# One transformer layer step: retention, differential and cross attention, gated feed-forward

A Trainium2 kernel in Tile, and a series of changes to it. Each change is traced through the code, then its result is given.

The kernel runs a layer over 512 prompt tokens and 64 sample tokens in phases: retention and differential attention, cross attention over a memory, then a gated feed-forward. In the weight products TensorE multiplies operands split into high and low `F32R` parts into PSUM, ScalarE and VectorE evacuate and normalise, and DRAM tiles such as `kvd`, `mixd` and `fd` carry data between phases. In the cross phase `cross_sample`, `cross_prompt`, `mem_block` and `fill` alternate; each `state_update` adds a key-value product to a decayed state block and stores it in `o["rets"]`. Buffers come from tagged pools: the activation slots `ac0` to `ac31` have one buffer each and are handed out by `slot`, `ct` and `rt`. Tile derives the semaphores from tile accesses, and a tile takes its slot at its first write, after the earlier tile in that slot is released.

## The inputs

The reference program's inputs, by name, type and shape:

~~~text
x_prompt: float32 [1, 512, 2048]
x_sample: float32 [8, 8, 2048]
cache_k: float32 [1, 80, 128, 8, 128]
cache_v: float32 [1, 80, 128, 8, 128]
state_ret: float32 [1, 8, 8, 128, 128]
cache_mem_k: float32 [1, 8, 256, 4, 128]
cache_mem_v: float32 [1, 8, 256, 4, 128]
page_table: int32 [8, 8]
mem_prompt: float32 [1, 256, 2048]
rel_bias: float32 [32, 8]
norm_pre_mix: float32 [1, 2048]
norm_post_mix: float32 [1, 2048]
norm_pre_x: float32 [1, 2048]
norm_post_x: float32 [1, 2048]
norm_pre_ffn: float32 [1, 2048]
norm_post_ffn: float32 [1, 2048]
norm_mem: float32 [1, 2048]
w_in: float32 [1, 2048, 7168]
w_out: float32 [1, 2048, 2048]
ret_gn: float32 [1, 1024]
diff_gn: float32 [1, 1024]
lam_q1: float32 [1, 64]
lam_k1: float32 [1, 64]
lam_q2: float32 [1, 64]
lam_k2: float32 [1, 64]
w_xq: float32 [1, 2048, 512]
w_xk: float32 [1, 2048, 512]
w_xv: float32 [1, 2048, 512]
w_xo: float32 [1, 512, 2048]
w_gate: float32 [1, 2048, 5632]
w_up: float32 [1, 2048, 5632]
w_down: float32 [1, 5632, 2048]
~~~

## The kernel

This version passes the check below. Parts that the changes do not touch are left out, as marked.

~~~python
import math
from contextlib import ExitStack
from types import SimpleNamespace
import numpy as np
import concourse.bacc as bacc
import concourse.bass as bass
import concourse.tile as tile
from concourse import mybir
from concourse._compat import with_exitstack
from concourse.bass_utils import run_bass_kernel_spmd
from concourse.masks import make_identity
F32 = mybir.dt.float32
F32R = mybir.dt.float32r
I32 = mybir.dt.int32
U32 = mybir.dt.uint32
AF = mybir.ActivationFunctionType
ALU = mybir.AluOpType
AX = mybir.AxisListType
PSUM = bass.MemoryType.PSUM
DRAM = bass.MemoryType.DRAM
P = 128
D = 2048
KT = D // P
TP, NB, TS = 512, 8, 8
NS = NB * TS
T = TP + NS
HN = T // 2
PAST = 1024
NPG = PAST // P
NPHYS = 80
NMEM = 256
XH = 4
DFF = 5632
FT = DFF // P
NFC = 5
EPS = 1e-6
LAM_INIT = 0.8 - 0.6 * math.exp(-0.3 * 0)
NEG = -1e30
BW = 640
GPM, GQM, GPX, GQX, GPF, GQF, GMEM, GRET, GDIF = 0, 16, 32, 48, 64, 80, 96, 112, 120
@with_exitstack
def step_kernel(ctx: ExitStack, tc: tile.TileContext, a: dict, o: dict):
    nc = tc.nc
    V, S, G, TE, SY = nc.vector, nc.scalar, nc.gpsimd, nc.tensor, nc.sync
    def act(out, in_, func, **kw):
        S.activation(out, in_, func, **kw)
    cp = ctx.enter_context(tc.tile_pool(name="cp", bufs=1))
    wp = ctx.enter_context(tc.tile_pool(name="wp", bufs=2))
    tg = ctx.enter_context(tc.tile_pool(name="tg", bufs=5))
    ap_ = ctx.enter_context(tc.tile_pool(name="acts", bufs=1))
    dp = ctx.enter_context(tc.tile_pool(name="dp", bufs=1, space=DRAM))
    ident = cp.tile([P, P], F32, name="ident")
    make_identity(nc, ident)
    ones = cp.tile([P, P], F32, name="ones")
    G.memset(ones, 1.0)
    epst = cp.tile([P, 1], F32, name="epst")
    G.memset(epst, EPS)
    gains = cp.tile([P, 128], F32, name="gains")
    SY.dma_start(gains, a["gains"])
    mixd = dp.tile([KT, P, T], F32, name="mixd")
    x1d = dp.tile([KT, P, T], F32, name="x1d")
    x2d = dp.tile([KT, P, T], F32, name="x2d")
    fd = dp.tile([FT, P, T], F32, name="fd")
    def bank(name):
        return pa.tile([P, 512], F32, tag="a", name=name)
    def t576(name):
        return tg.tile([P, T], F32, tag="t576", name=name)
    def halves(t):
        return t.rearrange("p (h n) -> p h n", h=2)
    def wraw(src, name, n=1024):
        raw = wp.tile([P, 1024], F32, tag="wraw", name=f"wr_{name}", bufs=3)
        SY.dma_start(raw[:, :n], src.rearrange("p a b -> p (a b)") if len(src.shape) == 3 else src)
        return raw[:, :n]
    def wsplit(raw, name, n=1024):
        hi = wp.tile([P, 1024], F32R, tag="whi", name=f"wh_{name}")[:, :n]
        act(hi, raw, AF.Copy)
        lo = wp.tile([P, 1024], F32R, tag="wlo", name=f"wl_{name}")[:, :n]
        V.tensor_tensor(lo, raw, hi.bitcast(F32), ALU.subtract)
        r = "p (k c) -> p k c"
        return hi.rearrange(r, c=P), lo.rearrange(r, c=P)
    def wload(src, name, n=1024):
        return wsplit(wraw(src, name, n), name, n)
# ... lines 83 to 89 left out
    def xhalves(hi, lo):
        return (hi[:, :HN], lo[:, :HN]), (hi[:, HN:], lo[:, HN:])
    def mm3(outs, w, x, start, stop):
        whi, wlo = w
        for i, (ws, xi) in enumerate(((whi, 0), (whi, 1), (wlo, 0))):
            for po, h in outs:
                TE.matmul(po, ws, x[h][xi], start=start and i == 0, stop=stop and i == 2)
    def dpair(name):
        t = pd.tile([P, 2, 512], F32, tag="d", name=name)
        outs = [(t[:, 0, :HN], 0), (t[:, 1, :HN], 1)]
        return outs, [(t[:, :, :HN], halves)]
    def apair(name, bk=None):
        t0, t1 = (bk or bank)(name + "a"), (bk or bank)(name + "b")
        outs = [(t0[:, :HN], 0), (t1[:, :HN], 1)]
        return outs, [(t0[:, :HN], lambda t: t[:, :HN]), (t1[:, :HN], lambda t: t[:, HN:T])]
# ... lines 105 to 136 left out
    def raw_evac(dst, parts, eng=0):
        for i, (ps, vw) in enumerate(parts):
            if i % 2 < eng:
                V.tensor_copy(vw(dst), ps)
            else:
                act(vw(dst), ps, AF.Copy)
    def bcast_rstd(accs, out, n, width, tag, bk=None, dve=True):
        accs = accs if isinstance(accs, list) else [accs]
        bk = bk or bank
        cw = next(c for c in (128, 96, 64) if width % c == 0)
        nch = width // cw
        pr = bk(f"{tag}_pr")
        for i in range(nch):
            for j, acc in enumerate(accs):
                TE.matmul(
                    pr[:cw, i : i + 1],
                    acc[:, i * cw : (i + 1) * cw],
                    ones[:, 0:1],
                    start=j == 0,
                    stop=j == len(accs) - 1,
                )
        r = cp.tile([P, 8], F32, tag="rsm", name=f"{tag}_r", bufs=2)
        act(r[:cw, :nch], pr[:cw, :nch], AF.Sqrt, scale=1.0 / n, bias=epst[:cw])
        V.reciprocal(r[:cw, :nch], r[:cw, :nch])
        if dve:
            V.tensor_tensor(
                out[:cw].rearrange("p (c j) -> p c j", j=cw),
                ident[:cw, :cw].unsqueeze(1).to_broadcast([cw, nch, cw]),
                r[:cw, :nch].unsqueeze(2).to_broadcast([cw, nch, cw]),
                ALU.mult,
            )
        else:
            for i in range(nch):
                act(out[:cw, i * cw : (i + 1) * cw], ident[:cw, :cw], AF.Copy, scale=r[:cw, i : i + 1])
        nh = (width + 511) // 512
        w = width // nh
        pbs = [bk(f"{tag}_ps{i}") for i in range(nh)]
        for i in range(nh):
            TE.matmul(pbs[i][:, :w], ones[:cw], out[:cw, i * w : (i + 1) * w], start=True, stop=True)
        for i in range(nh):
            o_ = out[:, i * w : (i + 1) * w]
            if i == nh - 1 and dve:
                V.tensor_copy(o_, pbs[i][:, :w])
            else:
                act(o_, pbs[i][:, :w], AF.Copy)
    SL = [f"ac{i}" for i in range(32)] + [f"sx{i}" for i in range(24)]
    spool = {}
    def slot(i, name, dtype=F32):
        pool = ap_ if i < 32 else spool["s2"]
        return pool.tile([P, T], dtype, tag=SL[i], name=name)
    acts = [None] * KT
    def new_act(k, nm):
        hi, lo = slot(k, f"{nm}h{k}", F32R), slot(16 + k, f"{nm}l{k}", F32R)
        acts[k] = xhalves(hi, lo)
        return hi, lo
    NAT = list(range(KT))
    def opslot(op, st):
        return op * 8 + st
    O11, O2H, O2L, OAH, OAL, OBH, OBL = range(7)
    O21, OT2, OT1, OT3, OT4, O22 = range(1, 7)
    SO = [k for st in range(8) for k in (st, st + 8)]
    def hl(t):
        return t[:, :HN], t[:, HN:]
    def strassen_env(fp, fbank):
# ... lines 201 to 204 left out
        def w2(name):
            return fp.tile([P, 1024], F32, tag="wraw2", name=name, bufs=3)
# ... lines 207 to 213 left out
        def put_x(k, y, gain):
# ... lines 215 to 218 left out
            if k < 8:
# ... lines 220 to 222 left out
                p1 = hl(fp.tile([P, T], F32R, tag="b12", name=f"b12_{st}", bufs=2))
# ... lines 224 to 227 left out
        def build_t(st):
            b11, b12 = xgs[st][:, :HN], xgs[st][:, HN:]
            b21, b22 = xgs[st + 8][:, :HN], xgs[st + 8][:, HN:]
            ta = fp.tile([P, T], F32, tag="tt", name=f"ta{st}", bufs=2)
            tb = fp.tile([P, T], F32, tag="tt", name=f"tb{st}", bufs=2)
# ... lines 233 to 238 left out
        def wsplit3(raw, name):
# ... lines 240 to 243 left out
            hi = fp.tile([P, 1024], F32R, tag="whi3", name=f"wh_{name}")
            act(hi, raw, AF.Copy)
            lo = fp.tile([P, 1024], F32R, tag="wlo3", name=f"wl_{name}")
# ... lines 247 to 249 left out
        def strassen(b0, b1, nm):
            def raw2(name, src=None):
                t = w2(f"w2_{name}")
                if src is not None:
                    SY.dma_start(t, src.rearrange("p a b -> p (a b)"))
                return t
            X, Y, Z = fbank(f"X{nm}"), fbank(f"Y{nm}"), fbank(f"Z{nm}")
# ... lines 257 to 267 left out
            def ctmp(name):
                return fp.tile([P, HN], F32, tag="ctmp", name=f"{name}{nm}", bufs=4)
# ... lines 270 to 299 left out
    with ExitStack() as pha:
        cA = pha.enter_context(tc.tile_pool(name="cA", bufs=1))
        rstd = cA.tile([P, T], F32, name="rstd")
        qd = dp.tile([8, P, T], F32, name="qd")
        gd = dp.tile([8, P, T], F32, name="gd")
        rawd = dp.tile([7, P, T], F32, name="rawd")
        kdec = cA.tile([P, 16], F32, name="kdec")
        kvd = dp.tile([NS, 8, 2 * P], F32, name="kvd")
        ph1 = pha.enter_context(ExitStack())
        spool["s2"] = ph1.enter_context(tc.tile_pool(name="s2a", bufs=1))
        fa = ph1.enter_context(tc.tile_pool(name="fa", bufs=1))
        pf1 = ph1.enter_context(tc.tile_pool(name="pf1", bufs=8, space=PSUM))
        def fb1(name):
            return pf1.tile([P, 512], F32, tag="f", name=name)
        e1 = strassen_env(fa, fb1)
        acc = fa.tile([P, T], F32, name="acc0")
# ... lines 316 to 339 left out
        lamv = cA.tile([64, 4], F32, name="lamv")
        SY.dma_start(lamv, a["lam"])
        lamp = cA.tile([64, 2], F32, name="lamp")
# ... lines 343 to 345 left out
        lame = cA.tile([P, 2], F32, name="lame")
        act(lame, lps[:, :2], AF.Exp)
        ncoef = cA.tile([P, 2], F32, name="ncoef")
# ... lines 349 to 351 left out
        dgn = cA.tile([P, 8], F32, name="dgn")
# ... lines 353 to 357 left out
        io = cA.tile([P, 1], I32, name="io")
        G.iota(io, pattern=[[0, 1]], base=0, channel_multiplier=1)
        iof = cA.tile([P, 1], F32, name="iof")
        V.tensor_copy(iof, io)
        idx = cA.tile([P, NB * NPG], U32, name="idx")
        V.tensor_scalar(idx, ptf, float(P), iof, ALU.mult, ALU.add)
        rb33 = cA.tile([33, 8], F32, name="rb33")
# ... lines 365 to 368 left out
        biasd = [dp.tile([P, BW], F32, name=f"biasd{h}") for h in range(8)]
        br8d = dp.tile([8, BW], F32, name="br8d")
# ... lines 371 to 380 left out
        rb4 = cA.tile([P, 8], F32, name="rb4")
        SY.dma_start(rb4, a["rel_bias4"])
        msel = cA.tile([P, 2, 16], F32, name="msel")
        SY.dma_start(msel, a["msel"])
        newm = cA.tile([P, 8], F32, name="newm")
# ... lines 386 to 388 left out
        selc = cA.tile([P, 64], F32, name="selc")
        V.scalar_tensor_tensor(selc, selp[:, 64:128], ncoef[:, 1:2], selp[:, 0:64], ALU.mult, ALU.add)
        SY.dma_start(kdec, a["kdec"])
        RAW = {0: 0, 8: 1, 16: 2, 4: 3, 5: 4, 6: 5, 7: 6}
        def gate_out(h, t):
            V.tensor_tensor(t, t, rstd, ALU.mult)
            act(t, t, AF.Silu)
            S.dma_start(gd[h], t)
# ... lines 397 to 422 left out
        pda = pha.enter_context(tc.tile_pool(name="pda", bufs=3, space=PSUM))
        paa = pha.enter_context(tc.tile_pool(name="paa", bufs=3, space=PSUM))
        pua = pha.enter_context(tc.tile_pool(name="pua", bufs=1, space=PSUM))
        pra = pha.enter_context(tc.tile_pool(name="pra", bufs=1, space=PSUM))
        def bank_a(name):
            return paa.tile([P, 512], F32, tag="a", name=name)
        def rbank(name):
            return pra.tile([P, 512], F32, tag="r", name=name)
        def half_block(src, xs, evac, name, order=NAT):
            ps = [None, None]
            ws = []
            for c in range(2):
                ws = wload(src[order[8 * c] // 8], f"{name}_{c}")
                for h in range(2):
                    if c == 0:
                        ps[h] = pda.tile([P, 512], F32, tag="d", name=f"{name}_{h}")
# ... lines 439 to 443 left out
        tA = pha.enter_context(tc.tile_pool(name="tA", bufs=2))
        def t512(name):
            return tA.tile([P, 512], F32, tag="t512", name=name, bufs=6)
        def r512(name):
            return tA.tile([P, 512], F32, tag="r512", name=name, bufs=4)
        def rsmall(name, w=2):
            return tA.tile([P, 8], F32, tag="smallr", name=name, bufs=2)[:, :w]
        def small(name, w=2):
            return tA.tile([P, 8], F32, tag="small", name=name, bufs=8)[:, :w]
        def kvt(name, w=1024):
            return tA.tile([P, 1024], F32, tag="kv", name=name, bufs=4)[:, :w]
# ... lines 455 to 461 left out
        qts = tA.tile([P, 8, NS], F32, name="qts", bufs=1)
        kts = tA.tile([P, 8, NS], F32, name="kts", bufs=1)
        vts = tA.tile([NS, 8, P], F32, name="vts", bufs=1)
        msb = tA.tile([P, 8, NS], F32, name="msb", bufs=1)
        def evac_mul(dst, parts, src):
            for ps, vw in parts:
                V.tensor_tensor(vw(dst), ps, vw(src), ALU.mult)
# ... lines 469 to 479 left out
        def load_bias(h):
            tb = t512(f"tb{h}")
            d = biasd[h]
            SY.dma_start(tb, bass.AP(tensor=d.tensor, offset=d.offset + 127, ap=[[BW - 1, P], [1, 512]]))
            return tb
        def prep_sample_bias():
            near = tA.tile([P, 512], F32, name="near", bufs=1)
            wt = tA.tile([P, 120], F32, name="wt", bufs=1)
            G.memset(wt, NEG)
            p0, p1 = bank_a("sb0"), bank_a("sb1")
            for i in range(2):
                ohs = kvt(f"ohs{i}", 520)
                SY.dma_start(ohs, a["oh_s"][i])
                lt = tA.tile([P, 8, 16], F32, tag="lt", name=f"lt{i}", bufs=1)
# ... lines 494 to 505 left out
        def norm_rows(on, src, ss):
            act(ss, ss, AF.Sqrt, scale=1.0 / P, bias=epst)
            V.reciprocal(ss, ss)
            V.tensor_tensor(
                on.rearrange("p (c v) -> p c v", c=4),
                src.rearrange("p (c v) -> p c v", c=4),
                ss.unsqueeze(2).to_broadcast([P, 4, P]),
                ALU.mult,
            )
        def to_cols(on, nm, bk=None):
            pt = (bk or bank_a)(f"nt_{nm}")
            for i in range(4):
                TE.transpose(pt[:, i * P : (i + 1) * P], on[:, i * P : (i + 1) * P], ident)
            return pt
        def norm_store(on, ss, dst, gcol, nm):
            norm_rows(on, on, ss)
            pt = to_cols(on, nm)
            om = t512(f"om_{nm}")
            act(om, pt, AF.Copy, scale=gcol)
            S.dma_start(dst, om)
        def diff_prompt(h):
            q, k, v = (tA.tile([P, TP], F32, tag=f"p{c}", name=f"p{c}{h}", bufs=1) for c in "qkv")
# ... lines 528 to 539 left out
            for qb in range(4):
                nk = P * (qb + 1)
                mx, nmx, sm, cf = (small(f"{n}{h}_{qb}") for n in ("mx", "nm", "sm", "cf"))
                pr = []
                for m in range(2):
# ... lines 545 to 551 left out
                    pr.append(st)
                V.tensor_scalar(nmx, mx, -1.0, None, ALU.mult)
                for m in range(2):
                    act(
                        pr[m][:, :nk], pr[m][:, :nk], AF.Exp, bias=nmx[:, m : m + 1], accum_out=sm[:, m : m + 1]
                    )
                V.reciprocal(cf, sm)
                V.tensor_tensor(cf, cf, ncoef, ALU.mult)
                V.tensor_scalar(pr[0][:, :nk], pr[0][:, :nk], cf[:, 0:1], None, ALU.mult)
# ... lines 561 to 574 left out
                sq = tA.tile([P, P], F32, tag="ssq", name=f"sq{h}_{qb}", bufs=1)
                act(sq, po[:, :P], AF.Square, accum_out=ss[:, qb : qb + 1])
            norm_store(on, ss, mixd[8 + h][:, :TP], dgn[:, h : h + 1], f"d{h}")
        def kv_load(src, pg, name):
            t = kvt(name)
            G.indirect_dma_start(t, None, src, bass.IndirectOffsetOnAxis(ap=idx[:, pg : pg + 1], axis=0))
            return t
        def sbank(name):
            return pua.tile([P, 512], F32, tag="u", name=name)
        def ssmall(name, w=2):
            return tA.tile([P, 8], F32, tag="smallu", name=name, bufs=8)[:, :w]
        def sample_unit(b):
            nm = f"u{b}"
            near, wt = sbias
            pr = tA.tile([P, PAST + NS], F32, tag="sp", name=f"p{nm}", bufs=1)
            mx = ssmall(f"mx{nm}", 3)
            qz = tA.tile([P, 4, 48], F32, tag="qz", name=f"qz{nm}", bufs=2)
            G.memset(qz, 0.0)
# ... lines 593 to 596 left out
            def qcols(h):
                return qz[:, h // 2, 16 * (h % 2) : 16 * (h % 2) + 32]
            for c in range(2):
                ps = sbank(f"s{nm}_{c}")
                for c2 in range(4):
                    kc = kv_load(a["ck"], b * NPG + 4 * c + c2, f"k{nm}_{c}_{c2}")
                    for e in range(2):
                        for hp in range(4):
# ... lines 605 to 612 left out
                            )
                bias = near[:, 0:1].to_broadcast([P, 512]) if c == 0 else near
                V.tensor_tensor_reduce(
                    pr[:, c * 512 : (c + 1) * 512], ps, bias, 1.0, -3e38, ALU.add, ALU.max, mx[:, c : c + 1]
# ... lines 617 to 636 left out
                ALU.max,
                mx[:, 2:3],
            )
            nmx, sm, cs = ssmall(f"nm{nm}", 1), ssmall(f"sm{nm}", 1), tA.tile([P, 64], F32, tag="cs", name=f"cs{nm}", bufs=1)
            V.tensor_reduce(nmx, mx, AX.X, ALU.max, negate=True)
            act(pr, pr, AF.Exp, bias=nmx, accum_out=sm)
            V.reciprocal(sm, sm)
            V.tensor_scalar(cs, selc, sm, None, ALU.mult)
            pt = sbank(f"at{nm}")
            ptn = sbank(f"atn{nm}")
            for i in range(8):
                TE.matmul(pt[:, i * 64 : (i + 1) * 64], pr[:, i * P : (i + 1) * P], cs, start=True, stop=True)
            TE.matmul(ptn[:NS, :64], pr[:, PAST:], cs, start=True, stop=True)
            at = tA.tile([P, 9 * 64 + 24], F32, tag="sat", name=f"at{nm}", bufs=1)
            G.memset(at[:, 512:], 0.0)
# ... lines 652 to 668 left out
            sq = tA.tile([P, P], F32, tag="ssq2", name=f"sq{nm}", bufs=1)
            rs = ssmall(f"rs{nm}", 2)
            for e in range(2):
                act(sq, po[:, e * P : (e + 1) * P], AF.Square, accum_out=rs[:, e : e + 1])
            act(rs, rs, AF.Sqrt, scale=1.0 / P, bias=epst)
            V.reciprocal(rs, rs)
            ob = tA.tile([P, 2, P], F32, tag="ob", name=f"ob{nm}", bufs=1)
            V.tensor_tensor(
                ob,
                po[:, : 2 * P].rearrange("p (b v) -> p b v", b=2),
                rs.unsqueeze(2).to_broadcast([P, 2, P]),
                ALU.mult,
            )
# ... lines 682 to 684 left out
            for e in range(2):
                V.tensor_tensor(
                    msb[:, e::2, b * 8 : b * 8 + 8],
                    pt2[:, e * P : (e + 1) * P].rearrange("p (h t) -> p h t", h=4)[:, :, 8 * e : 8 * e + 8],
                    dgn[:, e::2].unsqueeze(2).to_broadcast([P, 4, 8]),
                    ALU.mult,
                )
            if b == NB - 1:
                for h in range(8):
                    S.dma_start(mixd[8 + h][:, TP:], msb[:, h, :])
        NGA = 5
        omd = dp.tile([7 - NGA, P, T], F32, name="omd")
        rot = [None, None]
        scz = tA.tile([NS, NB, 32], F32, name="scz", bufs=1)
        G.memset(scz, 0.0)
        def prep_ret():
            rt = tA.tile([P, 2 * T], F32, name="rot", bufs=1)
            rot[0], rot[1] = rt[:, :T], rt[:, T:]
            SY.dma_start(rot[0], a["rotc"])
            SY.dma_start(rot[1], a["rots"])
# ... lines 705 to 715 left out
        def ret_dense(h):
            q = tA.tile([P, T], F32, tag="q", name=f"rq{h}")
            k = tA.tile([P, T], F32, tag="k", name=f"rk{h}")
            v = tA.tile([P, T], F32, tag="v", name=f"rv{h}", bufs=1)
# ... lines 720 to 730 left out
        def ret_head(h, q, k, v):
            gam = 1.0 - 2.0 ** (-5.0 - h)
            cd, g8 = gam**128, gam**8
            rc = tA.tile([P, 384], F32, tag="rc", name=f"rc{h}", bufs=1)
            SY.dma_start(rc, a["retc"][h])
            s0 = tA.tile([P, NB, P], F32, tag="s0", name=f"s0_{h}", bufs=1)
            SY.dma_start(s0, a["state"][h])
            pk, pv = rbank(f"rkn{h}"), rbank(f"rvn{h}")
            for i in range(4):
# ... lines 740 to 743 left out
            act(vn, pv, AF.Copy)
            pss = rbank(f"rsn{h}")
            TE.transpose(pss[:NS, 0:P], k[:, TP:], ident)
            TE.transpose(pss[:NS, P : 2 * P], v[:, TP:], ident)
            TE.matmul(pss[:NS, 256:320], k[:, TP:], q[:, TP:], start=True, stop=True)
            kvs = tA.tile([NS, 2 * P], F32, tag="kvs", name=f"kvs{h}", bufs=2)
            kns, vns = kvs[:, :P], kvs[:, P:]
            V.tensor_scalar(kns, pss[:NS, 0:P], kdec[:NS, 8 + h : 9 + h], None, ALU.mult)
            V.tensor_copy(vns, pss[:NS, P : 2 * P])
            S.dma_start(kvd[:, h, :], kvs)
            V.tensor_tensor(
                scz[:, :, 24:32],
                pss[:NS, 256:320].rearrange("p (b t) -> p b t", b=NB),
                rc[:NS, 256:320].rearrange("p (b t) -> p b t", b=NB),
                ALU.mult,
            )
            pc = rbank(f"rsc{h}")
            for i in range(4):
                cs = slice(i * P, (i + 1) * P)
                TE.matmul(pc[:, cs], k[:, cs], q[:, cs], start=True, stop=True)
            sc = r512(f"rsc{h}")
            V.tensor_tensor(
                sc.rearrange("p (c j) -> p c j", c=4),
                pc.rearrange("p (c j) -> p c j", c=4),
                rc[:, 0:128].unsqueeze(1).to_broadcast([P, 4, P]),
                ALU.mult,
            )
            qd = t576(f"qd{h}")
            G.tensor_tensor(
                qd[:, :TP].rearrange("p (c j) -> p c j", c=4),
                q[:, :TP].rearrange("p (c j) -> p c j", c=4),
                rc[:, 128:256].unsqueeze(1).to_broadcast([P, 4, P]),
                ALU.mult,
            )
            G.tensor_tensor(qd[:, TP:], q[:, TP:], rc[:, 320:384], ALU.mult)
            pst = rbank(f"rst{h}")
            for i in range(4):
                cs = slice(i * P, (i + 1) * P)
                TE.matmul(pst[:, cs], kn[:, cs], vn[:, cs], start=True, stop=True)
            st = r512(f"rst{h}")
            V.tensor_copy(st[:, 0:P], pst[:, 0:P])
# ... lines 785 to 795 left out
            for i in range(4):
                cs = slice(i * P, (i + 1) * P)
                TE.matmul(po[:, cs], sc[:, cs], vn[:, cs], start=True, stop=i == 0)
                if i > 0:
                    TE.matmul(po[:, cs], qd[:, cs], st[:, (i - 1) * P : i * P], start=False, stop=True)
            ss = rsmall(f"rss{h}", 4)
            on = r512(f"ron{h}")
            for i in range(4):
                sq = tA.tile([P, P], F32, tag="ssqr", name=f"rsq{h}_{i}", bufs=1)
# ... lines 805 to 811 left out
            for g in range(2):
                pg = pos[:, g * P : (g + 1) * P]
                TE.matmul(
                    pg,
                    scz[:, 4 * g : 4 * g + 4, :].rearrange("p b c -> p (b c)"),
                    vns,
                    start=True,
                    stop=False,
                    skip_group_check=True,
                )
                for j in range(4):
                    c0 = TP + 8 * (4 * g + j) - 24
                    TE.matmul(
                        pg[32 * j : 32 * j + 32],
                        qd[:, c0 : c0 + 32],
                        s0[:, 4 * g + j, :],
                        start=False,
                        stop=True,
# ... lines 830 to 832 left out
            for g in range(2):
                sq = tA.tile([P, P], F32, tag="ssqr", name=f"rsqs{h}_{g}", bufs=1)
# ... lines 835 to 838 left out
            V.tensor_tensor(
                ob.rearrange("p (g v) -> p g v", g=2),
                pos[:, : 2 * P].rearrange("p (g v) -> p g v", g=2),
                rs.unsqueeze(2).to_broadcast([P, 2, P]),
                ALU.mult,
            )
# ... lines 845 to 847 left out
            act(
                om[:, TP:].rearrange("p (b t) -> p b t", b=NB),
                pt2[:, : 2 * P].rearrange("p (b c) -> p b c", b=NB)[:, :, 24:32],
                AF.Copy,
                scale=gcol,
# ... lines 853 to 859 left out
                def ev(parts):
                    evac_mul(gt, parts, rstd)
                    act(gt, gt, AF.Silu)
# ... lines 863 to 888 left out
    pd = pctx.enter_context(tc.tile_pool(name="pd", bufs=2, space=PSUM))
    pa = pctx.enter_context(tc.tile_pool(name="pa", bufs=3, space=PSUM))
    pu_ = pctx.enter_context(tc.tile_pool(name="pu", bufs=1, space=PSUM))
    bctx = ctx.enter_context(ExitStack())
    m0 = ctx.enter_context(ExitStack())
    m0p = m0.enter_context(tc.tile_pool(name="m0", bufs=1))
    yctx = ExitStack()
    yp = yctx.enter_context(tc.tile_pool(name="yp", bufs=1))
    korder = list(range(8, 16)) + list(range(8))
    def prep_mix(k):
        if k == 7:
            return
        m = t576(f"mx{k}")
        SY.dma_start(m, mixd[k])
        hi, lo = new_act(k, "mx")
        split(hi, lo, m)
# ... lines 905 to 917 left out
    acc1 = yp.tile([P, T], F32, name="acc1")
    acc2 = m0p.tile([P, T], F32, name="acc2")
    rsb = yp.tile([P, T], F32, name="rsb")
    xr = [yp.tile([P, T], F32, tag=f"xr{k}", name=f"xr{k}") for k in range(KT)]
    mk = post_evac(lambda j: xr[j], acc1, GQM)
    gemm_group(a["w_out_g"], acts, [mk(j) for j in range(2)], "wo0", korder, prep_mix)
    mp = yctx.enter_context(tc.tile_pool(name="mp", bufs=1))
    macc = mp.tile([P, NMEM], F32, name="macc")
    mrs = mp.tile([P, NMEM], F32, name="mrs")
    mact = []
    def prep_mem():
        for k in range(KT):
            mt = t576(f"mt{k}")
            SY.dma_start(mt[:, :NMEM], a["memT"][k])
            mhl = mp.tile([P, 2, NMEM], F32R, name=f"mhl{k}")
# ... lines 933 to 940 left out
    def mem_block(j):
        po = pd.tile([P, 2, 512], F32, tag="d", name=f"mem{j}")[:, 0, :NMEM]
        for kh in range(2):
            ws = wload(a["w_mem"][j, kh], f"mem{j}_{kh}")
            for k8 in range(8):
                k = kh * 8 + k8
                mm3([(po, 0)], (ws[0][:, k8, :], ws[1][:, k8, :]), mact[k], k == 0, k == KT - 1)
        t = m0p.tile([P, NMEM], F32, tag=f"mk{j}" if j < 4 else "mvt", name=f"mkv{j}")
        V.tensor_tensor(t, po, mrs, ALU.mult)
        S.dma_start(o["memT"][j], t)
        if j < 4:
            mkT.append(t)
        else:
            pv = bank(f"mvt{j}")
            for i in range(2):
                TE.transpose(pv[:, i * P : (i + 1) * P], t[:, i * P : (i + 1) * P], ident)
            vn = m0p.tile([P, NMEM], F32, name=f"mvn{j}")
            act(vn, pv[:, :NMEM], AF.Copy)
            mvn.append(vn)
    for j in range(2, KT):
        gemm_block(a["w_out"][j], acts, mk(j), f"wo{j}", korder)
        if j == 6:
            prep_mem()
            bcast_rstd(macc, mrs, D, NMEM, "mrs")
    for j in range(4):
        mem_block(j)
    bcast_rstd(acc1, rsb, D, T, "rsb1")
    def add_dram(y, src, direct):
        if direct:
# ... lines 970 to 987 left out
    rsx = m0p.tile([P, T], F32, name="rsx")
    xqs = m0p.tile([P, XH, NS + 24], F32, name="xqs")
    G.memset(xqs[:, :, NS:], 0.0)
    xq = [None] * XH
    u0 = pu_.tile([P, 512], F32, tag="u", name="xq_u")
# ... lines 993 to 1002 left out
    def ev_xq_raw(h):
        def f(_):
            V.tensor_tensor(xq[h], xq[h], rsx, ALU.mult)
            V.tensor_copy(xqs[:, h, :NS], xq[h][:, TP:])
        return f
    gemm_group(
# ... lines 1009 to 1014 left out
        prs=xprs,
        pre=lambda: bcast_rstd(acc2, rsx, D, T, "rsx"),
        raw=xq,
    )
    ctl = [opslot(op, st) for st in (1, 2, 3, 6) for op in range(4)]
    rul = [opslot(op, 7) for op in range(4)]
    cti = [0, 0, 0]
    def cl(name):
        i = cti[0] % KT
        cti[0] += 1
        return yp.tile([P, T], F32, tag=f"xr{i}", name=name)[:, :512]
    def ct(name):
        i = ctl[cti[1] % len(ctl)]
        cti[1] += 1
        return slot(i, name)[:, :512]
    def rt(name):
        i = rul[cti[2] % len(rul)]
        cti[2] += 1
        return slot(i, name)[:, :512]
    def load_kvs(i, sl):
        t = slot(sl, f"kvs{i}_{sl}")[:NS, :512].rearrange("p (h c) -> p h c", h=2)
        SY.dma_start(t, kvd[:, 2 * i : 2 * i + 2, :])
        return t
    kvs = [load_kvs(i, opslot(i, 0)) for i in range(4)]
    bdm = cp.tile([NS, NB], F32, name="bdm")
    SY.dma_start(bdm, a["bdm"])
    def state_update(i, s0, vbd, kv, pu):
        h, c = i // 2, i % 2
        SY.dma_start(s0, a["state"][h][:, 4 * c : 4 * c + 4, :].rearrange("p b v -> p (b v)"))
        V.tensor_tensor(
            vbd.rearrange("p (b v) -> p b v", b=4),
            kv[:, h % 2 : h % 2 + 1, P:].to_broadcast([NS, 4, P]),
            bdm[:, 4 * c : 4 * c + 4].unsqueeze(2).to_broadcast([NS, 4, P]),
            ALU.mult,
        )
        TE.matmul(pu, kv[:, h % 2, :P], vbd, start=True, stop=True)
        V.scalar_tensor_tensor(s0, s0, (1.0 - 2.0 ** (-5.0 - h)) ** 8, pu, ALU.mult, ALU.add)
        S.dma_start(o["rets"][h][:, 4 * c : 4 * c + 4, :].rearrange("p b v -> p (b v)"), s0)
    NBF = 12
    sui = iter(range(16))
    def fill(n):
        for _ in range(n):
            i = next(sui)
            pu = pd.tile([P, 2, 512], F32, tag="d", name=f"ru{i}")[:, 0, :]
            state_update(i, rt(f"s0_{i}"), rt(f"vbd{i}")[:NS], kvs[i // 4], pu)
    oact, oxs = [], []
    for h in range(XH):
        hi = slot(opslot(h, 4), f"oh{h}", F32R)
        lo = slot(opslot(h, 5), f"ol{h}", F32R)
        oact.append((hi, lo))
        oxs.append(xhalves(hi, lo))
    xos = m0p.tile([P, XH, NS], F32, name="xos")
    SC = 128.0**-0.5
    def small2(name, w):
        return m0p.tile([P, 8], F32, tag="sm2", name=name, bufs=8)[:, :w]
    def softmax_rows(ps, pr, n, nm):
        nmx, sm = small2(f"m{nm}", n), small2(f"z{nm}", n)
        V.tensor_reduce(nmx, ps, AX.X, ALU.max, negate=True)
        V.tensor_scalar(nmx, nmx, SC, None, ALU.mult)
        for j in range(n):
            act(pr[j], ps[:, j, :], AF.Exp, scale=SC, bias=nmx[:, j : j + 1], accum_out=sm[:, j : j + 1])
        V.reciprocal(sm, sm)
        return sm
    def cross_sample(b0):
        nm = f"s{b0}"
        kcs, vcs = [], []
        for j in range(2):
            kk, vv = [], []
            for i in range(2):
                t = cl(f"xkc{b0 + j}_{i}")
                SY.dma_start(t, a["cmk"][b0 + j, i])
                kk.append(t)
            for i in range(2):
                t = cl(f"xvc{b0 + j}_{i}")
                SY.dma_start(t, a["cmv"][b0 + j, i])
                vv.append(t)
            kcs.append(kk)
            vcs.append(vv)
        ps = pu_.tile([P, 512], F32, tag="u", name=f"xss{b0}")
        for j in range(2):
            for hh in range(XH):
                TE.matmul(
                    ps[32 * hh : 32 * hh + 32, j * NMEM : (j + 1) * NMEM],
                    xqs[:, hh, 8 * (b0 + j) : 8 * (b0 + j) + 32],
                    kcs[j][hh // 2][:, (hh % 2) * NMEM : (hh % 2 + 1) * NMEM],
                    start=True,
                    stop=True,
                )
        psv = ps.rearrange("p (j k) -> p j k", j=2)
        pr = ct(f"yp{b0}")
        sm = softmax_rows(psv, [pr[:, j * NMEM : (j + 1) * NMEM] for j in range(2)], 2, nm)
        prv = pr.rearrange("p (j k) -> p j k", j=2)
        V.tensor_tensor(prv, prv, sm.unsqueeze(2).to_broadcast([P, 2, NMEM]), ALU.mult)
        pt = bank(f"yt{b0}")
        for i in range(4):
            TE.transpose(pt[:, i * P : (i + 1) * P], pr[:, i * P : (i + 1) * P], ident)
        ptb = ct(f"ypt{b0}")
        act(ptb, pt, AF.Copy)
        po = bank(f"yo{b0}")
        for j in range(2):
            for i in range(2):
                for hh in range(XH):
                    c0 = (2 * j + i) * P + 32 * hh
                    TE.matmul(
                        po[32 * hh : 32 * hh + 32, j * P : (j + 1) * P],
                        ptb[:, c0 : c0 + 32],
                        vcs[j][i][:, hh * P : (hh + 1) * P],
                        start=i == 0,
                        stop=i == 1,
                    )
        ob = ct(f"yob{b0}")[:, : 2 * P]
        V.tensor_copy(ob, po[:, : 2 * P])
        pt2 = bank(f"yt2{b0}")
        for j in range(2):
            TE.transpose(pt2[:, j * P : (j + 1) * P], ob[:, j * P : (j + 1) * P], ident)
        V.tensor_copy(
            xos[:, :, 8 * b0 : 8 * b0 + 16].rearrange("p h (j t) -> p j h t", j=2),
            pt2[:, : 2 * P].rearrange("p (j h t) -> p j h t", j=2, h=XH)[:, :, :, 0:8],
        )
    def cross_prompt(h):
        ps = pd.tile([P, 2, 512], F32, tag="d", name=f"xs{h}")
        for qb in range(4):
            TE.matmul(
                ps[:, qb // 2, (qb % 2) * NMEM : (qb % 2 + 1) * NMEM],
                xq[h][:, qb * P : (qb + 1) * P],
                mkT[h],
                start=True,
                stop=True,
            )
        psv = ps.rearrange("p a (b k) -> p (a b) k", b=2)
        prs = [ct(f"xp{h}_{i}") for i in range(2)]
        sm = softmax_rows(psv, [prs[j // 2][:, (j % 2) * NMEM : (j % 2 + 1) * NMEM] for j in range(4)], 4, f"p{h}")
        pt = [bank(f"xt{h}_{k}") for k in range(2)]
        for i in range(2):
            prv = prs[i].rearrange("p (j k) -> p j k", j=2)
            V.tensor_tensor(
                prv, prv, sm[:, 2 * i : 2 * i + 2].unsqueeze(2).to_broadcast([P, 2, NMEM]), ALU.mult
            )
            for j in range(2):
                for k in range(2):
                    qb = 2 * i + j
                    TE.transpose(
                        pt[k][:, qb * P : (qb + 1) * P], prs[i][:, j * NMEM + k * P : j * NMEM + (k + 1) * P], ident
                    )
        pts = [ct(f"xpt{h}_{k}") for k in range(2)]
        act(pts[0], pt[0], AF.Copy)
        V.tensor_copy(pts[1], pt[1])
        po = bank(f"xo{h}")
        for k in range(2):
            TE.matmul(po, mvn[h][:, k * P : (k + 1) * P], pts[k], start=k == 0, stop=k == 1)
        split(oact[h][0][:, :TP], oact[h][1][:, :TP], po)
    cross_sample(0)
    cross_sample(2)
    mem_block(4)
    fill(4)
    mem_block(5)
    cross_prompt(0)
    cross_sample(4)
    cross_prompt(1)
    cross_sample(6)
    mem_block(6)
    fill(4)
    cross_prompt(2)
    mem_block(7)
    cross_prompt(3)
    fill(4)
    dsq = m0p.tile([P, 1], F32, name="dsq")
    act(dsq, epst, AF.Sqrt)
# ... lines 1183 to 1186 left out
    spool["s2"] = ctx.enter_context(tc.tile_pool(name="s2", bufs=1))
    fp = ctx.enter_context(tc.tile_pool(name="fp", bufs=1))
    acc3 = fp.tile([P, T], F32, name="acc3")
    acc4 = fp.tile([P, T], F32, name="acc4")
    rsf = fp.tile([P, T], F32, name="rsf")
    def w2(name):
        return fp.tile([P, 1024], F32, tag="wraw2", name=name, bufs=3)
    yslot = {}
    free = [opslot(op, 7) for op in range(7)] + [opslot(op, 6) for op in range(7)]
    for st in range(6, -1, -1):
        for k in (st, st + 8):
            yslot[k] = free.pop(0)
    yx = [None] * KT
    def ydst(j):
        yx[j] = slot(yslot[j], f"yx{j}") if j in yslot else w2(f"yx{j}")[:, :T]
        return yx[j]
    mk = post_evac(ydst, acc3, GQX)
    for j in range(KT):
        outs, parts = dpair(f"xo_{j}")
# ... lines 1206 to 1212 left out
    pf = ctx.enter_context(tc.tile_pool(name="pf", bufs=8, space=PSUM))
    def fbank(name):
        return pf.tile([P, 512], F32, tag="f", name=name)
    kvs = {i: load_kvs(i, opslot(OAH, 1 + i - NBF // 4)) for i in range(NBF // 4, 4)}
    vsl = [opslot(OAH, 3), opslot(OAL, 0)]
    def fill2(n):
        for _ in range(n):
            i = next(sui)
            s0 = slot(opslot(OAL, 1 + (i - NBF) % 5), f"s0_{i}")[:, :512]
            state_update(i, s0, slot(vsl[i % 2], f"vbd{i}")[:NS, :512], kvs[i // 4], fbank(f"ru{i}"))
    fill2(1)
    def rbk(name):
        t = fbank(name)
        if name.endswith("_pr"):
            fill2(1)
        return t
    bcast_rstd(acc3, rsf, D, T, "rsb2", rbk)
    fill2(16 - NBF - 2)
    e2 = strassen_env(fp, fbank)
    def prep_b2(k):
        ym = yx[k]
        y = t576(f"ym2_{k}")
        V.tensor_tensor(y, ym, rsf, ALU.mult)
        add_dram(y, x1d[k], k in (0, 8))
        e2.put_x(k, y, gains[:, GPF + k : GPF + k + 1])
        S.dma_start(x2d[k], y)
        if k == 0:
            act(acc4, y, AF.Square)
        else:
            act(ym, y, AF.Square)
            G.tensor_tensor(acc4, acc4, ym, ALU.add)
    gt = {}
    g4 = [apair(f"gu{j}", fbank) for j in range(4)]
    gut = [t576(f"gu{j}") for j in range(4)]
    def ev_gate(i):
        def f(_):
            V.tensor_tensor(gut[2 * i], gut[2 * i], rsf, ALU.mult)
            act(gut[2 * i], gut[2 * i], AF.Silu)
        return f
    def ev_up(i):
        def f(_):
            u = gut[2 * i + 1]
            V.tensor_tensor(u, u, rsf, ALU.mult)
            V.tensor_tensor(u, u, gut[2 * i], ALU.mult)
            S.dma_start(fd[i], u)
        return f
# ... lines 1259 to 1270 left out
    for p in range(1, FT // 2):
        b0, b1 = 2 * p, 2 * p + 1
        steps = e2.strassen(a["w_gate"][b0], a["w_gate"][b1], f"g{p}")
        next(steps)
        if p == 1:
            bcast_rstd(acc4, rsf, D, T, "rsf", fbank, dve=False)
            for ev in (ev_gate(0), ev_up(0), ev_gate(1), ev_up(1)):
                ev(None)
        gs = next(steps)
        for t in gs:
            V.tensor_tensor(t, t, rsf, ALU.mult)
            act(t, t, AF.Silu)
        steps = e2.strassen(a["w_up"][b0], a["w_up"][b1], f"u{p}")
        next(steps)
        us = next(steps)
        for i in range(2):
            V.tensor_tensor(us[i], us[i], rsf, ALU.mult)
            V.tensor_tensor(us[i], us[i], gs[i], ALU.mult)
            S.dma_start(fd[b0 + i], us[i])
    ORD = [O11, OAH, OAL, OBH, OBL, O2H, O2L]
    sfree = [opslot(op, st) for op in ORD for st in range(8)]
    fsl = [sfree[:16], sfree[16:32]]
    ysl = sfree[40:56]
    wsl = sfree[:40]
    accy = acc3
    def load_f(c, n):
        fs = []
        for i in range(n):
            t = t576(f"f{c}_{i}")
            SY.dma_start(t, fd[c * 8 + i])
            hi = slot(fsl[c % 2][2 * i], f"fh{c}_{i}", F32R)
            lo = slot(fsl[c % 2][2 * i + 1], f"fl{c}_{i}", F32R)
            split(hi, lo, t)
            fs.append((hi, lo))
        return fs
    ys = [None] * KT
    x2 = []
    for c in range(NFC):
        fs = [xhalves(*f) for f in load_f(c, 8)]
        for j in range(KT):
            if c == NFC - 1 and j >= 2 and j % 2 == 0:
                for k in range(j - 2, KT if j == 14 else j):
                    t = slot(sfree[24 + k], f"x2_{k}")
                    SY.dma_start(t, x2d[k])
                    x2.append(t)
            ws = wload(a["w_down"][c, j], f"dn{c}_{j}")
            outs, parts = apair(f"dn{c}_{j}", fbank)
            for i in range(8):
                mm3(outs, (ws[0][:, i, :], ws[1][:, i, :]), fs[i], i == 0, i == 7)
            if c == 0:
                ys[j] = slot(ysl[j], f"ys{j}")
            for ps, vw in parts:
                if c == 0:
# ... lines 1324 to 1328 left out
    rsy = acc4
    accb = rsf
    SPL = 320
    cols = [slice(0, SPL), slice(SPL, T)]
    held = iter(sfree[:16])
    def w2r(name):
        return fp.tile([P, 1024], F32R, tag="wraw2", name=name, bufs=3)
    def last_w(l):
        raw = wraw(a["w_down_l"][l], f"dl{l}")
        r = "p (k c) -> p k c"
        if l in (4, 5, 6):
            out = []
            for jj in range(2):
                hi = slot(next(held), f"wh_dl{l}_{jj}", F32R)[:, :512]
                lo = slot(next(held), f"wl_dl{l}_{jj}", F32R)[:, :512]
                split(hi, lo, raw[:, jj * 512 : (jj + 1) * 512])
                out.append((hi.rearrange(r, c=P), lo.rearrange(r, c=P)))
# ... lines 1346 to 1348 left out
        elif l == 1:
            hi, lo = w2r("wh_dl1"), fp.tile([P, 1024], F32R, tag="wlo3", name="wl_dl1")
        elif l == 7:
            hi = fp.tile([P, 1024], F32R, tag="whi3", name="wh_dl7")
            lo = None
        else:
            hi = wp.tile([P, 1024], F32R, tag="whi", name=f"wh_dl{l}")
            lo = wp.tile([P, 1024], F32R, tag="wlo", name=f"wl_dl{l}")
# ... lines 1357 to 1359 left out
        for jj in range(2):
            js = slice(jj * 512, (jj + 1) * 512)
            lj = slot(next(held), f"wl_dl{l}_{jj}", F32R)[:, :512] if lo is None else lo[:, js]
            if lo is None:
                V.tensor_tensor(lj, raw[:, js], hi[:, js].bitcast(F32), ALU.subtract)
# ... lines 1365 to 1427 left out
    def bucket(n):
        n = np.maximum(n, 0)
        nf = np.maximum(n, 1).astype(f4)
        lrg = 16 + (np.log(nf / f4(16)) / f4(math.log(8)) * f4(16)).astype(np.int32)
        return np.where(n < 16, n, np.minimum(lrg, 31))
# ... lines 1433 to 1458 left out
def _wblocks(w, rows=8):
    k, n = w.shape
    return np.ascontiguousarray(
        w.reshape(k // (rows * P), rows, P, n // P, P).transpose(3, 0, 2, 1, 4)
    )
def _wgroup(ws, order):
    w = np.stack([v.reshape(KT, P, P)[order] for v in ws])
    nb = len(ws)
    return np.ascontiguousarray(
        w.reshape(nb, KT // 2, 2, P, P).transpose(1, 3, 0, 2, 4).reshape(KT // 2, P, nb * 2, P)
    )
def kernel(**inp):
    n = {k: np.asarray(v) for k, v in inp.items()}
    perm = np.concatenate([np.arange(0, 128, 2), np.arange(1, 128, 2)])
    A = {}
# ... lines 1474 to 1485 left out
    A["rel_bias4"] = np.tile(n["rel_bias"], (4, 1))
# ... lines 1487 to 1533 left out
    aps = {k: nc.dram_tensor(k, v.shape, mybir.dt.from_np(v.dtype), kind="ExternalInput").ap() for k, v in A.items()}
    ops = {k: nc.dram_tensor("o_" + k, s, F32, kind="ExternalOutput").ap() for k, s in outs.items()}
# ... lines 1536 to 1538 left out
    R = {k: np.asarray(res["o_" + k]) for k in outs}
# ... lines 1540 to 1560 left out
~~~

## The check

Each version is built for the chip and then run in the instruction-level simulator with its race detector on. The run must end, and the outputs must be finite and agree with the reference within bounds. A version can fail by a data race (a PSUM bank conflict among them), a semaphore race, a deadlock, NaN or inf, wrong values, a read of memory that it has not written, or a refusal by the build. The simulator fills memory that was never written with NaN and refuses most reads of bytes that still belong to an earlier tile. Tile gives a tile its slot at its first write; tiles of one tag take their slots in the order in which the code first writes them, while other ready work may be reordered; a deadlock over slots is found when the kernel is built.

## Change 1, to the kernel above

~~~diff
--- before.py
+++ after.py
@@ -1031,32 +1031,29 @@
         i = rul[cti[2] % len(rul)]
         cti[2] += 1
         return slot(i, name)[:, :512]
-    def load_kvs(i, sl):
-        t = slot(sl, f"kvs{i}_{sl}")[:NS, :512].rearrange("p (h c) -> p h c", h=2)
-        SY.dma_start(t, kvd[:, 2 * i : 2 * i + 2, :])
-        return t
-    kvs = [load_kvs(i, opslot(i, 0)) for i in range(4)]
-    bdm = cp.tile([NS, NB], F32, name="bdm")
+    kvs = [slot(opslot(op, 0), f"kvs{op}")[:NS, :512].rearrange("p (h c) -> p h c", h=2) for op in range(4)]
+    for op in range(4):
+        SY.dma_start(kvs[op], kvd[:, 2 * op : 2 * op + 2, :])
+    bdm = m0p.tile([NS, NB], F32, name="bdm")
     SY.dma_start(bdm, a["bdm"])
-    def state_update(i, s0, vbd, kv, pu):
+    def state_update(i, sl, pu):
         h, c = i // 2, i % 2
+        s0, vbd = sl(f"s0_{i}"), sl(f"vbd{i}")[:NS]
         SY.dma_start(s0, a["state"][h][:, 4 * c : 4 * c + 4, :].rearrange("p b v -> p (b v)"))
         V.tensor_tensor(
             vbd.rearrange("p (b v) -> p b v", b=4),
-            kv[:, h % 2 : h % 2 + 1, P:].to_broadcast([NS, 4, P]),
+            kvs[h // 2][:, h % 2 : h % 2 + 1, P:].to_broadcast([NS, 4, P]),
             bdm[:, 4 * c : 4 * c + 4].unsqueeze(2).to_broadcast([NS, 4, P]),
             ALU.mult,
         )
-        TE.matmul(pu, kv[:, h % 2, :P], vbd, start=True, stop=True)
+        TE.matmul(pu, kvs[h // 2][:, h % 2, :P], vbd, start=True, stop=True)
         V.scalar_tensor_tensor(s0, s0, (1.0 - 2.0 ** (-5.0 - h)) ** 8, pu, ALU.mult, ALU.add)
         S.dma_start(o["rets"][h][:, 4 * c : 4 * c + 4, :].rearrange("p b v -> p (b v)"), s0)
-    NBF = 12
     sui = iter(range(16))
     def fill(n):
         for _ in range(n):
             i = next(sui)
-            pu = pd.tile([P, 2, 512], F32, tag="d", name=f"ru{i}")[:, 0, :]
-            state_update(i, rt(f"s0_{i}"), rt(f"vbd{i}")[:NS], kvs[i // 4], pu)
+            state_update(i, rt, pd.tile([P, 2, 512], F32, tag="d", name=f"ru{i}")[:, 0, :])
     oact, oxs = [], []
     for h in range(XH):
         hi = slot(opslot(h, 4), f"oh{h}", F32R)
@@ -1170,12 +1167,13 @@
     mem_block(5)
     cross_prompt(0)
     cross_sample(4)
+    fill(4)
     cross_prompt(1)
     cross_sample(6)
     mem_block(6)
-    fill(4)
     cross_prompt(2)
     mem_block(7)
+    fill(4)
     cross_prompt(3)
     fill(4)
     dsq = m0p.tile([P, 1], F32, name="dsq")
@@ -1213,21 +1211,7 @@
     pf = ctx.enter_context(tc.tile_pool(name="pf", bufs=8, space=PSUM))
     def fbank(name):
         return pf.tile([P, 512], F32, tag="f", name=name)
-    kvs = {i: load_kvs(i, opslot(OAH, 1 + i - NBF // 4)) for i in range(NBF // 4, 4)}
-    vsl = [opslot(OAH, 3), opslot(OAL, 0)]
-    def fill2(n):
-        for _ in range(n):
-            i = next(sui)
-            s0 = slot(opslot(OAL, 1 + (i - NBF) % 5), f"s0_{i}")[:, :512]
-            state_update(i, s0, slot(vsl[i % 2], f"vbd{i}")[:NS, :512], kvs[i // 4], fbank(f"ru{i}"))
-    fill2(1)
-    def rbk(name):
-        t = fbank(name)
-        if name.endswith("_pr"):
-            fill2(1)
-        return t
-    bcast_rstd(acc3, rsf, D, T, "rsb2", rbk)
-    fill2(16 - NBF - 2)
+    bcast_rstd(acc3, rsf, D, T, "rsb2", fbank)
     e2 = strassen_env(fp, fbank)
     def prep_b2(k):
         ym = yx[k]
~~~

The change runs all sixteen `state_update` calls from four `fill(4)` calls among the cross-attention steps, drops the later `fill2` path with its `kvs` reload, and moves `bdm` into `m0p`. Two things are to be checked: whether the four `kvs` tiles keep their slots until the last `state_update` reads them, and whether the `rt` slots and `pd` banks rotate without a circular wait at the new `fill` positions.

`kvs[op]` sits in `opslot(op, 0)`, which is slots 0, 8, 16 and 24. In the cross steps `ctl` names the slots with st 1, 2, 3 and 6, `oact` those with st 4 and 5, and `rul` slots 7, 15, 23 and 31. None shares a tag with `kvs`. Four calls of `fill(4)` draw 0 to 15 from `sui`, and update i reads `kvs[h // 2]`, which is index i // 4. All sixteen stand before `dsq = m0p.tile(`, where `m0p` is still open, so `kvs` and `bdm` last until their final read.

Each update takes two of four `rt` slots, so for these slots update i, from 2 on, waits for the store of `s0` and the matmul on `vbd` in update i - 2. Tag `d` of `pd` has two slots. A `mem` tile ends at `V.tensor_tensor(t, po, mrs, ALU.mult)`, an `xs` tile at the Exp activations, a `ru` tile at `V.scalar_tensor_tensor`. No step claims a second `d` tile while holding one. Every wait points to earlier code, so no circle closes.

Verdict: it passes the check.

Result: the version passed the check.

## Change 2, on top of change 1

~~~diff
--- before.py
+++ after.py
@@ -1053,7 +1053,7 @@
     def fill(n):
         for _ in range(n):
             i = next(sui)
-            state_update(i, rt, pd.tile([P, 2, 512], F32, tag="d", name=f"ru{i}")[:, 0, :])
+            state_update(i, ct, pd.tile([P, 2, 512], F32, tag="d", name=f"ru{i}")[:, 0, :])
     oact, oxs = [], []
     for h in range(XH):
         hi = slot(opslot(h, 4), f"oh{h}", F32R)
~~~

The change makes `fill` take its `s0` and `vbd` tiles from the `ct` rotation over `ctl` instead of the `rt` rotation over `rul`. Two things are to be checked: whether each tile from `ct` in `cross_sample` and `cross_prompt` has its last read before its slot goes to a later tile, and whether the `ctl` slots are disjoint from those holding `kvs` and `oact`.

`cross_sample` takes three tiles from `ct`, `cross_prompt` four and each `state_update` now two, which makes 12 + 16 + 32 = 60 claims over the sixteen entries of `ctl`. A slot therefore returns after sixteen claims, while one step holds four at most. Each step reads its `ct` tiles only within itself: `s0` ends at the store to `o["rets"]`, `vbd` at the matmul into `pu`, `yob` and `yp` at their transposes, `xpt` at the matmul into `po`. For example, counting from 0, `s0_0` is claim 6 and its slot goes to claim 22, `vbd4`, in the second `fill(4)`. Every claim waits for a step that stands earlier in the code, so data survive and no circle forms.

`ctl` holds 1, 2, 3 and 6, each also plus 8, 16 and 24. `kvs` holds 0, 8, 16 and 24; `oact` holds 4 and 5 with the same offsets. The sets are disjoint. Both helpers return `slot(i, name)[:, :512]`, so shape and dtype are unchanged.

Verdict: it passes the check.

Result: the version passed the check.

## Change 3, on top of change 1

~~~diff
--- before.py
+++ after.py
@@ -746,17 +746,12 @@
             TE.transpose(pss[:NS, 0:P], k[:, TP:], ident)
             TE.transpose(pss[:NS, P : 2 * P], v[:, TP:], ident)
             TE.matmul(pss[:NS, 256:320], k[:, TP:], q[:, TP:], start=True, stop=True)
-            kvs = tA.tile([NS, 2 * P], F32, tag="kvs", name=f"kvs{h}", bufs=2)
-            kns, vns = kvs[:, :P], kvs[:, P:]
+            kns = tA.tile([NS, P], F32, tag="kns", name=f"kns{h}", bufs=1)
+            vns = tA.tile([NS, P], F32, tag="vns", name=f"vns{h}", bufs=1)
             V.tensor_scalar(kns, pss[:NS, 0:P], kdec[:NS, 8 + h : 9 + h], None, ALU.mult)
             V.tensor_copy(vns, pss[:NS, P : 2 * P])
-            S.dma_start(kvd[:, h, :], kvs)
-            V.tensor_tensor(
-                scz[:, :, 24:32],
-                pss[:NS, 256:320].rearrange("p (b t) -> p b t", b=NB),
-                rc[:NS, 256:320].rearrange("p (b t) -> p b t", b=NB),
-                ALU.mult,
-            )
+            scs = tA.tile([NS, NS], F32, tag="scs", name=f"scs{h}", bufs=1)
+            V.tensor_tensor(scs, pss[:NS, 256:320], rc[:NS, 256:320], ALU.mult)
             pc = rbank(f"rsc{h}")
             for i in range(4):
                 cs = slice(i * P, (i + 1) * P)
~~~

The change splits the `kvs` tile in `ret_head` into `kns` and `vns`, removes the store to `kvd`, and writes the masked sample scores to a new tile `scs` instead of `scz`. Two things are to be checked: whether `kvd` holds every head's keys and values when the later `kvs` loads read it, and whether `scz` holds the head's scores when the matmuls into `pg` read it.

`kvd` is a DRAM tile of [64, 8, 256], and `S.dma_start(kvd[:, h, :], kvs)` is the store by which `ret_head` fills one head of it. The diff deletes that store and leaves keys and values in `kns` and `vns`, SBUF tiles of `tA`. The later loop still issues `SY.dma_start(kvs[op], kvd[:, 2 * op : 2 * op + 2, :])`. For op = 0 this reads 64 x 2 x 256 elements, heads 0 and 1, that nobody has stored. The simulator holds NaN there, so the load meets non-finite data. On a chip, too, every `state_update` would take in bytes that are not the keys and values.

`scz` is cleared by `G.memset(scz, 0.0)`, and the deleted `V.tensor_tensor` wrote its columns 24:32. The new scores go to `scs`, while the matmul into `pg` still takes `scz[:, 4 * g : 4 * g + 4, :]`. It multiplies zeros by `vns`, so the samples lose their within-block term. That second fault runs earlier but is finite and would appear only when outputs are compared, so the load from `kvd` is met first.

Verdict: it produces NaN or inf.

Result: the version produced NaN or inf.

~~~text
NonfiniteError: kvd_92 has 32768 nan elements, 100%
~~~
